# A change to a kernel

A Trainium2 kernel in raw Bass for eight cores. Each change is traced through the code before it is run; then its result is given, and at the end why.

## The inputs

From the reference program:

~~~python
D_MODEL = 1024
BATCH = 1
SEQ = 512
DEPTH = 2
N_MIXERS = 2
N_LAYERS_A = (DEPTH + N_MIXERS - 1) // N_MIXERS
N_LAYERS_B = DEPTH // N_MIXERS
D_FF = 2816
FFN_RESIDUAL_SCALE = 0.5
N_SUBLAYER_NORMS = 6
SGU_DIM = 2 * D_MODEL
SGU_GROUPS = 8
SGU_GROUP_DIM = SGU_DIM // SGU_GROUPS
CHUNK = 128
CONV_DIM = D_MODEL
CONV_WIDTH = 31
EPS = 1e-6
kernel_name = "hybrid_sgu_conformer_conv_macaron"
_drawn_inputs = setup_inputs
def setup_inputs(seed: int = 0) -> dict:
    key = jax.random.key(seed)
    ks = jax.random.split(key, 18)
    f32 = jnp.float32
    nrm = lambda k, shape, scale: (jax.random.normal(k, shape, f32) * scale).astype(f32)
    x = jax.random.normal(ks[0], (BATCH, SEQ, D_MODEL), f32)
    norm_g = 1.0 + nrm(ks[1], (DEPTH, N_SUBLAYER_NORMS, D_MODEL), 0.05)
    ff_w_gate = nrm(ks[2], (DEPTH, 2, D_MODEL, D_FF), D_MODEL ** -0.5)
    ff_w_up = nrm(ks[3], (DEPTH, 2, D_MODEL, D_FF), D_MODEL ** -0.5)
    ff_w_down = nrm(ks[4], (DEPTH, 2, D_FF, D_MODEL), D_FF ** -0.5)
    sgu_w_in = nrm(ks[5], (N_LAYERS_A, D_MODEL, 2 * SGU_DIM), D_MODEL ** -0.5)
    sgu_ln_g = 1.0 + nrm(ks[6], (N_LAYERS_A, SGU_DIM), 0.05)
    sgu_ln_b = nrm(ks[7], (N_LAYERS_A, SGU_DIM), 0.02)
    sgu_w_spatial = nrm(ks[8], (N_LAYERS_A, SGU_GROUPS, CHUNK, CHUNK), CHUNK ** -0.5)
    sgu_b_spatial = 1.0 + nrm(ks[9], (N_LAYERS_A, SGU_GROUPS, CHUNK), 0.1)
    sgu_w_out = nrm(ks[10], (N_LAYERS_A, SGU_DIM, D_MODEL), SGU_DIM ** -0.5)
    conv_w_pw1 = nrm(ks[11], (N_LAYERS_B, D_MODEL, 2 * CONV_DIM), D_MODEL ** -0.5)
    conv_w_dw = nrm(ks[12], (N_LAYERS_B, CONV_WIDTH, CONV_DIM), CONV_WIDTH ** -0.5)
    conv_b_dw = nrm(ks[13], (N_LAYERS_B, CONV_DIM), 0.02)
    conv_ln_g = 1.0 + nrm(ks[14], (N_LAYERS_B, CONV_DIM), 0.05)
    conv_ln_b = nrm(ks[15], (N_LAYERS_B, CONV_DIM), 0.02)
    conv_w_pw2 = nrm(ks[16], (N_LAYERS_B, CONV_DIM, D_MODEL), CONV_DIM ** -0.5)
    return {
        "x": x, "norm_g": norm_g,
        "ff_w_gate": ff_w_gate, "ff_w_up": ff_w_up, "ff_w_down": ff_w_down,
        "sgu_w_in": sgu_w_in, "sgu_ln_g": sgu_ln_g, "sgu_ln_b": sgu_ln_b,
        "sgu_w_spatial": sgu_w_spatial, "sgu_b_spatial": sgu_b_spatial, "sgu_w_out": sgu_w_out,
        "conv_w_pw1": conv_w_pw1, "conv_w_dw": conv_w_dw, "conv_b_dw": conv_b_dw,
        "conv_ln_g": conv_ln_g, "conv_ln_b": conv_ln_b, "conv_w_pw2": conv_w_pw2,
    }
def setup_inputs(seed=0):
    import zlib
    import numpy as np
    out = dict(_drawn_inputs(seed))
    spreads = {}
    factors = {'sgu_ln_b': 6.467, 'conv_ln_b': 5.229}
    for name, (base, spread) in spreads.items():
        noise = np.random.default_rng([zlib.crc32(name.encode()), seed]).standard_normal(out[name].shape)
        drawn = base * np.exp(spread * noise) if base else spread * noise
        out[name] = __import__('jax').numpy.asarray(drawn.astype(out[name].dtype))
    for name, factor in factors.items():
        out[name] = (out[name] * factor).astype(out[name].dtype)
    return out
~~~

## The kernel

This version passes the check below. Parts that the changes do not touch are left out, as marked.

~~~python
from contextlib import ExitStack
import numpy as np
import concourse.bass as bass
from concourse import mybir
F32 = mybir.dt.float32
F32R = mybir.dt.float32r
ACT = mybir.ActivationFunctionType
ALU = mybir.AluOpType
P = 128
CORES = 8
SEQ = 512
D_MODEL = 1024
KT = D_MODEL // P
# ... lines 14 to 17 left out
GROUPS = 8
GD = SGU_DIM // GROUPS
CHUNK = 128
# ... lines 21 to 23 left out
OWN = SEQ // CORES
BEFORE = 32
MID = BEFORE + OWN
SLOTS = 192
BAND = 32
STRIPS = P // BAND
M, L = (0, 1, 2), (1, 2)
X = (4, 5)
XS = slice(BAND * X[0], BAND * (X[-1] + 1))
WIDE = 512
SLABS = 4
PIECE = SLABS * WIDE
HALF = WIDE // 2
Y_WIDE = D_MODEL // STRIPS
# ... lines 38 to 40 left out
QUARTER = HALF // STRIPS
TAIL = TAIL_STEPS * QUARTER
KIND, SUPERS, OUT_BANDS, OUT_CHUNKS, PRE, POST = range(6)
SUBS = [("ffn", [(n, X) for n in FFN_SUPERS], X, (3, 4, 4), 0, 1),
        ("sgu", [((0, 1, 2, 3), X), ((4, 5, 6, 7), M)], M, (4, 4), 2, 3),
        ("ffn", [(n, M) for n in FFN_SUPERS], M, (3, 4, 4), 4, 5),
        ("ffn", [(n, M) for n in FFN_SUPERS], M, (3, 4, 4), 6, 7),
# ... lines 48 to 53 stand in the diff
PIECES = []
for q, sub in enumerate(SUBS):
    PIECES += [("in", q, s, half) for steps, _ in sub[SUPERS] for half in range(2) for s in steps]
    PIECES += [("out", q, j) for j in range(N_OUT[q])]
PLACE = {piece: n for n, piece in enumerate(PIECES)}
RING = 16
SPLIT = PIECES[:PLACE["in", 1, 4, 0]]
# ... lines 61 to 67 left out
        at = slot_of(piece)
# ... lines 69 to 77 left out
SLOT_USERS = slot_users()
# ... lines 79 to 103 left out
    if phase in WHOLE_BANKS and unit in WHOLE_BANKS[phase]:
# ... lines 105 to 115 left out
    steps, bands = SUBS[q][SUPERS][n]
# ... lines 117 to 119 left out
    for q, sub in enumerate(SUBS):
# ... lines 121 to 131 left out
DVE_TAPS, ACT_TAPS, OWN_TAPS = range(0, 11), range(11, 21), range(21, TAPS)
# ... lines 133 to 152 left out
    def at(self, event):
        return self.sem, self.count[event]
    def now(self, event):
        assert self.events[self.raised] == event, (self.events[self.raised], event)
        self.raised += 1
        return self.sem
def build_trunk(nc, x_in, params, spatial, causal, sgu_gain_shift, sgu_bias, weights, out):
    with ExitStack() as ctx:
# ... lines 161 to 165 left out
        def sb(name, shape, dt=F32, at=None):
            n = 4 * int(np.prod(shape[1:]))
            return nc.alloc_sbuf_tensor_at(name, shape, dt, offset=region(n) if at is None else at)
        x_fm = sb("x_fm", [P, KT, SLOTS])
        xs = sb("xs", [P, KT, SLOTS])
        sq = sb("sq", [P, KT, SLOTS])
        add_x = sb("add_x", [P, KT, BAND])
# ... lines 173 to 177 left out
        mid_at = region(4 * max(FT * (2 * P + 2 * BAND), (6 + 3 + 3) * WIDE + ST * MID,
# ... lines 179 to 181 left out
        h_x = sb("h_x", [P, FT, 2 * BAND], at=mid_at + 8 * FT * P)
        h_fm = sb("h_fm", [P, FT, MID], at=mid_at)
        v = sb("v", [P, STRIPS, WIDE], at=mid_at)
        v_x = sb("v_x", [P, len(X), WIDE], at=mid_at + 4 * STRIPS * WIDE)
        u = sb("u", [P, 3, WIDE], at=mid_at + 4 * 6 * WIDE)
        gated = sb("gated", [P, 3, WIDE], at=mid_at + 4 * 9 * WIDE)
        g_fm = sb("g_fm", [P, ST, MID], at=mid_at + 4 * 12 * WIDE)
        conv_in = sb("conv_in", [P, KT, MID], at=mid_at)
        conv_y = sb("conv_y", [P, KT, OWN], at=mid_at + 4 * KT * MID)
        conv_sq = sb("conv_sq", [P, KT, OWN], at=mid_at + 4 * KT * (MID + OWN))
        z_fm = sb("z_fm", [P, KT, OWN], at=mid_at + 4 * KT * (MID + 2 * OWN))
# ... lines 193 to 198 stand in the diff
        ln_inv = sb("ln_inv", [P, OWN], at=ln_at + 4 * OWN)
        gate = sb("gate", [P, 2, HALF])
        h_at = region(4 * 6 * HALF)
        h = sb("h", [P, 6, HALF], at=h_at)
        y = sb("y", [P, 3, Y_WIDE], at=h_at)
        y_w = sb("y_w", [P, D_MODEL], at=h_at + 4 * 2 * Y_WIDE)
        w_mix = sb("w_mix", [P, GROUPS, MID])
        mask = sb("mask", [P, MID])
        w_mix_x = sb("w_mix_x", [P, STRIPS, len(X), 2, BAND])
        w_spatial_x = sb("w_spatial_x", [P, len(X), 2, BAND])
        mask_x = sb("mask_x", [P, len(X), BAND])
# ... lines 210 to 218 left out
        same_token = sb("same_token", [P, BAND])
        par = sb("par", [P, N_PARAM])
        eps = sb("eps", [P, 1])
        four_eps = sb("four_eps", [P, 1])
# ... lines 223 to 226 left out
        y_ms = sb("y_ms", [P, 6])
# ... lines 228 to 246 left out
        bank = [ctx.enter_context(nc.psum_tensor(f"bank{i}", [P, WIDE], F32)) for i in range(8)]
# ... lines 248 to 251 left out
        def col(c):
            return slice(c, c + 1)
        def strip(g):
            return slice(BAND * g, BAND * (g + 1))
        def tokens(band, n=1):
            return slice(BAND * band, BAND * (band + n))
        def gain_row(row):
            return gains[:, row, :].rearrange("p (k o) -> p k o", o=1).broadcast_to([P, KT, BAND])
        def sums(phase, unit):
            return bank[bank_of(phase, unit)]
# ... lines 262 to 269 left out
        def turned_y(phase, band):
            return sums(phase, band)[:, Y_WIDE:2 * Y_WIDE]
# ... lines 272 to 279 left out
        def sem(name):
            return ctx.enter_context(nc.semaphore(name))
# ... lines 282 to 290 left out
        const_ready = Signal(sem("const_ready"), ["eps", "four_eps", "ones", "zero", "ident", "w_mix_x"])
        masked = Signal(sem("masked"), ["whole"] + [(g, n) for g in range(STRIPS) for n in range(len(X))])
        squared = Signal(sem("squared"), [(0, w) for w in (0, 1, "four", "two", "one")]
                         + [(q, unit, w) for q in range(1, len(SUBS)) for unit in (["w"] if q == 1 else []) + list(SUBS[q - 1][OUT_BANDS])
# ... lines 295 to 300 left out
        rooted = Signal(sem("rooted"), [e for q in range(len(SUBS)) for e in [("pre", q)]
                                        + ([("v",), ("vx",)] if is_kind(q, "sgu") else []) + ([("conv", b) for b in range(len(L))] if is_kind(q, "conv") else [])
                                        + ([("post", q, "w")] if q == 0 else []) + [("post", q, band) for band in SUBS[q][OUT_BANDS]]])
        y_w_scaled = Signal(sem("y_w_scaled"), range(2))
        y_scaled = Signal(sem("y_scaled"), out_bands)
        act_tap = Signal(sem("act_tap"), ACT_TAPS)
        conv_act = Signal(sem("conv_act"), [("squares", b) for b in range(len(L))] + [("z", b, k) for b in range(len(L)) for k in range(KT)])
        token_ready = Signal(sem("token_ready"), ["same"])
        lo_done = Signal(sem("lo_done"), hi_done.events)
        x_lo_done = Signal(sem("x_lo_done"), x_hi_done.events)
        xs_first = Signal(sem("xs_first"), range(KT))
        h_lo_done = Signal(sem("h_lo_done"), h_hi_done.events)
        w_step = Signal(sem("w_step"), [("stats", 0), ("stats", 1), "mv", "ms", "inv"] + [("x", k) for k in range(KT)] + ["xs"])
        rows_kept = Signal(sem("rows_kept"), ["rows"])
        made = Signal(sem("made"), [e for e in in_units if not is_kind(e[0][1], "sgu")])
        pre_scaled = Signal(sem("pre_scaled"), range(len(SUBS)))
# ... lines 317 to 323 stand in the diff
        shifted = Signal(sem("shifted"), [(band, n) for band in M for n in range(2)])
        u_step = Signal(sem("u_step"), [(band, w) for band in M for w in ("gain", "shift")])
        mix_step = Signal(sem("mix_step"), [(band, w) for band in M for w in ("mul", "add")])
        dve_tap = Signal(sem("dve_tap"), DVE_TAPS)
        own_tap = Signal(sem("own_tap"), [(j, w) for j in OWN_TAPS for w in ("mul", "add")])
        conv_dve = Signal(sem("conv_dve"), [(w, b) for words in (["sum"], ["mean", "centred"], ["var"], ["inv", "scaled"])
                                            for b in range(len(L)) for w in words])
        used = Signal(sem("used"), PIECES)
        parts_used = Signal(sem("parts_used"), SPLIT_SLABS)
        filled = Signal(sem("filled"), [(phase, band) for phase in BASE for band in bands_of(phase)[:-1] if phase[0] != "mix"])
# ... lines 334 to 336 left out
        y_moment = Signal(sem("y_moment"), out_bands)
        y_turned = Signal(sem("y_turned"), out_bands)
# ... lines 339 to 362 left out
        def complete(phase, band):
            if phase[0] == "mix":
                return mixed.at(band)
            if band not in bands_of(phase):
                return parts_used.at((("in", phase[1], band[1], 1) if phase[0] == "in" else ("out", 0, N_OUT[0] - 1), SLABS - 1))
            if band != bands_of(phase)[-1]:
                return filled.at((phase, band))
            if phase[0] == "out":
                return used.at(("out", phase[1], N_OUT[phase[1]] - 1))
            return used.at(("in", phase[1], SUBS[phase[1]][SUPERS][phase[2]][0][-1], 1))
# ... lines 373 to 398 left out
        def _(sp):
            for n, piece in enumerate(PIECES):
                if n in (0, SLAB_PIECES):
                    half = n // SLAB_PIECES
                    tiles = slice(half * SLABS, (half + 1) * SLABS)
                    sp.dma_start(x_fm[:, tiles, :], x_in[:, tiles, :]).then_inc(x_loaded[half], 16)
# ... lines 405 to 411 left out
                before = SLOT_USERS[piece][0]
                if before is not None and slot_of(piece) >= SPLIT_RING and before in SPLIT_SET:
                    sp.wait_ge(*parts_used.at((before, SLABS - 1)))
                elif before is not None:
                    sp.wait_ge(*used.at(before))
# ... lines 417 to 478 left out
        def _(act):
            act.dma_start(par[:, 0:O_DW_B], params[:, 0:O_DW_B]).then_inc(par_loaded, 16)
            act.preload_act_table(ACT.Sqrt)
            def pre_root_of(q):
                act.wait_ge(*turn_done.at(("stat", q)))
                n = len(PRE_UNITS[q])
                act.activation(pre_root[:, 0:n], turn_bank(("stat", q))[:, 0:n], ACT.Sqrt, scale=1.0 / D_MODEL,
                               bias=eps[:]).then_inc(rooted.now(("pre", q)), 1)
            def function(phase, unit):
# ... lines 488 to 491 left out
                scale = pre_inv[:, pre_column(q, unit)]
                if is_kind(q, "sgu"):
# ... lines 494 to 497 left out
                    act.activation(dst, sums(phase, unit)[:], ACT.Gelu_apprx_tanh, scale=scale).then_inc(func_done.now((phase, unit)), 1)
# ... lines 499 to 503 left out
                act.activation(gated_part(gate[:, i % 2, :], phase, unit), gate_or_up(phase, unit, 0), func,
                               scale=scale).then_inc(func_done.now((phase, unit)), 1)
            def copy_turn(use):
                _, q, n, pair = use
                act.wait_ge(*turn_done.at(use))
                if use in h_hi_done.count:
                    first, many = 2 * pair[0][1], 2 * len(pair)
                    src = turn_bank(use)[:].rearrange("p (k i) -> p k i", i=P)[:, 0:many, :]
                    act.activation(h_hi[:, first:first + many, :], src, ACT.Copy).then_inc(h_hi_done.now(use), 1)
                    return
                if is_kind(q, "sgu"):
                    src = turn_bank(use)[:].rearrange("p (k i) -> p k i", i=BAND)
                    act.activation(g_fm[:, :, tokens(pair[0])], src, ACT.Copy).then_inc(turn_copied.now(use), 1)
                    return
                steps, many = SUBS[q][SUPERS][n][0], len(pair)
# ... lines 519 to 521 left out
                act.activation(dst, src, ACT.Copy).then_inc(turn_copied.now(use), 1)
            def hi(n, between=None):
                piece = SPLIT[n]
                for j in range(SLABS):
# ... lines 526 to 532 left out
                    act.activation(w_part(w_hi, piece)[:, at], raw(piece)[:, at], ACT.Copy).then_inc(hi_done.now((piece, j)), 1)
            def x_hi_of(q, k):
# ... lines 535 to 538 left out
                act.activation(x_hi[:, k, :], x_fm[:, k, 0:P], ACT.Copy, scale=gains[:, SUBS[q][PRE], k:k + 1]).then_inc(x_hi_done.now((q, k)), 1)
            def first_ffn():
# ... lines 541 to 565 left out
                act.preload_act_table(ACT.Sqrt)
                act.wait_ge(*w_step.at("ms"))
                act.activation(w_root[:], w_ms[:], ACT.Sqrt, scale=4.0, bias=four_eps[:]).then_inc(rooted.now(("post", 0, "w")), 1)
                act.wait_ge(*w_step.at("inv"))
                for n in range(2):
                    act.activation(y_w[:, n * WIDE:(n + 1) * WIDE], sums(("out", 0), ("y", n))[:], ACT.Copy,
                                   scale=w_inv[:]).then_inc(y_w_scaled.now(n), 1)
# ... lines 573 to 578 left out
            def output(q):
                ffn = is_kind(q, "ffn")
                phase = ("out", q)
                bands = SUBS[q][OUT_BANDS]
                def root(band):
                    act.wait_ge(*y_moment.at((q, band)))
                    act.activation(post_root[:, col(bands.index(band))], square_root_column(phase, band), ACT.Sqrt,
                                   scale=1.0 if ffn else 1.0 / STRIPS, bias=four_eps[:] if ffn else eps[:]).then_inc(rooted.now(("post", q, band)), 1)
                def scaled(band):
                    pos = bands.index(band)
# ... lines 589 to 598 stand in the diff
                    scaled(band)
                    if q == 0:
                        hi(PLACE["in", 1, X.index(band), 0] + PARTS_AT - 1)
            def scaled_taps():
                act.wait_ge(*turn_copied.at(("turn", 4, 0, pairs(M)[-1])))
                act.wait_ge(conv_loaded, 16)
                for n, j in enumerate(ACT_TAPS):
                    if n >= TAP_SLOTS:
                        act.wait_ge(*tap_added.at(ACT_TAPS[n - TAP_SLOTS]))
                    for k in range(KT):
                        ins = act.activation(tap_act[:, n % TAP_SLOTS, k, :], conv_in[:, k, CONV_AT + j:CONV_AT + j + OWN], ACT.Copy,
                                             scale=dw[:, k, j:j + 1])
                    ins.then_inc(act_tap.now(j), 1)
            act.wait_ge(par_loaded, 16)
            act.wait_ge(*const_ready.at("four_eps"))
            first_ffn()
            for q, sub in enumerate(SUBS):
# ... lines 616 to 619 left out
                if is_kind(q, "sgu"):
                    for s in range(2, 2 * STRIPS - PARTS_AT):
# ... lines 622 to 624 left out
                for n, (steps, bands) in enumerate(sub[SUPERS]):
                    if is_kind(q, "sgu") and n == 1:
                        act.preload_act_table(ACT.Sqrt)
                        act.wait_ge(*v_step.at("mv"))
                        act.activation(v_root[:], v_mv[:, 1:2], ACT.Sqrt, bias=eps[:]).then_inc(rooted.now(("v",)), 1)
                        act.wait_ge(*turn_done.at(("moment", 1)))
                        act.activation(vx_root[:], turn_bank(("moment", 1))[:, 0:len(X)], ACT.Sqrt, scale=1.0 / STRIPS,
                                       bias=eps[:]).then_inc(rooted.now(("vx",)), 1)
# ... lines 633 to 637 left out
                if is_kind(q, "conv"):
# ... lines 639 to 643 left out
                    for b in range(len(L)):
                        act.wait_ge(*conv_dve.at(("var", b)))
                        act.activation(ln_root[:, strip(b)], ln_sum[:, 1, strip(b)], ACT.Sqrt, scale=1.0 / D_MODEL,
                                       bias=eps[:]).then_inc(rooted.now(("conv", b)), 1)
                    act.preload_act_table(ACT.Silu)
                    for b in range(len(L)):
                        act.wait_ge(*conv_dve.at(("scaled", b)))
                        for k in range(KT):
                            act.activation(z_fm[:, k, strip(b)], conv_y[:, k, strip(b)], ACT.Silu, scale=cln_g[:, k:k + 1],
                                           bias=cln_b[:, k:k + 1]).then_inc(conv_act.now(("z", b, k)), 1)
# ... lines 654 to 656 left out
        def _(dve):
            def pre_inverse(q):
                n = len(PRE_UNITS[q])
                dve.wait_ge(*rooted.at(("pre", q)))
                dve.reciprocal(pre_inv[:, 0:n], pre_root[:, 0:n]).then_inc(pre_scaled.now(q), 1)
            def gate_product(phase, unit):
# ... lines 663 to 666 left out
                dve.scalar_tensor_tensor(out=gated_part(h[:, i % 6, :], phase, unit), in0=gate_or_up(phase, unit, 1),
                                         scalar=pre_inv[:, pre_column(phase[1], unit)], in1=gated_part(gate[:, i % 2, :], phase, unit),
                                         op0=ALU.mult, op1=ALU.mult).then_inc(made.now((phase, unit)), 1)
# ... lines 670 to 683 left out
            def x_lo_of(q, k):
                dve.wait_ge(*x_hi_done.at((q, k)))
                dve.scalar_tensor_tensor(out=x_lo[:, k, :], in0=x_fm[:, k, 0:P], scalar=gains[:, SUBS[q][PRE], k:k + 1],
                                         in1=x_hi[:, k, :].bitcast(F32), op0=ALU.mult, op1=ALU.subtract).then_inc(x_lo_done.now((q, k)), 1)
            def h_lo_after(n, i, rest=False):
                uses = [use for use in turns_of(0, n) if use in h_lo_done.count]
                for use in uses[i:] if rest else uses[i:i + 1]:
                    first, many = 2 * use[3][0][1], 2 * len(use[3])
# ... lines 692 to 695 left out
            def first_ffn():
# ... lines 697 to 699 left out
                def of_bands(tiles):
                    for k in tiles:
                        dve.tensor_scalar(xs[:, k, XS], x_fm[:, k, XS], gains[:, SUBS[0][PRE], k:k + 1], None, ALU.mult).then_inc(xs_first.now(k), 1)
# ... lines 703 to 729 left out
            def whole_output():
                for n in range(2):
                    dve.wait_ge(*complete(("out", 0), ("y", n)))
                    dve.bn_stats(out=w_stats[:, n, :], in_=sums(("out", 0), ("y", n))[:]).then_inc(w_step.now(("stats", n)), 1)
                dve.wait_ge(*w_step.at(("stats", 1)))
                dve.bn_aggr(out=w_mv[:], in_=w_stats[:].rearrange("p n s -> p (n s)")).then_inc(w_step.now("mv"), 1)
                dve.wait_ge(*w_step.at("mv"))
                dve.scalar_tensor_tensor(out=w_ms[:], in0=w_mv[:, 0:1], scalar=w_mv[:, 0:1], in1=w_mv[:, 1:2],
                                         op0=ALU.mult, op1=ALU.add).then_inc(w_step.now("ms"), 1)
                dve.wait_ge(*rooted.at(("post", 0, "w")))
                dve.reciprocal(w_inv[:], w_root[:]).then_inc(w_step.now("inv"), 1)
                y_moments(0, X[0])
                for k in range(KT):
# ... lines 743 to 745 left out
                    dve.scalar_tensor_tensor(out=x_fm[:, k, 0:P], in0=turned, scalar=gains[:, SUBS[0][POST], k:k + 1], in1=x_fm[:, k, 0:P],
                                             op0=ALU.mult, op1=ALU.add).then_inc(w_step.now(("x", k)), 1)
# ... lines 748 to 750 left out
                y_moments(0, X[1])
                lo(PLACE["in", 1, 0, 0] + PARTS_AT - 1)
                post_inverse(0, X[1])
                new_x(0, X[0])
                new_x(0, X[1])
# ... lines 756 to 758 left out
                gain = gains[:, SUBS[1][PRE], :].rearrange("p (k o) -> p k o", o=1).broadcast_to([P, KT, MID])
                dve.tensor_tensor(xs[:, :, mid], x_fm[:, :, mid], gain, ALU.mult).then_inc(w_step.now("xs"), 1)
                for s in range(2, 2 * STRIPS - PARTS_AT + 1):
                    lo(PLACE["in", 1, 0, 0] + s + PARTS_AT - 1)
            def y_moments(q, band):
                pos = SUBS[q][OUT_BANDS].index(band)
                dve.wait_ge(*complete(("out", q), band))
                dve.bn_stats(out=y_stats[:, pos, :], in_=sums(("out", q), band)[:, 0:Y_WIDE]).then_inc(y_step.now((q, band, "stats")), 1)
                dve.wait_ge(*y_step.at((q, band, "stats")))
                dve.bn_aggr(out=y_mv[:, pos, :], in_=y_stats[:, pos, :]).then_inc(y_step.now((q, band, "mv")), 1)
                dve.wait_ge(*y_step.at((q, band, "mv")))
                dve.scalar_tensor_tensor(out=y_ms[:, col(pos)], in0=y_mv[:, pos, 0:1], scalar=y_mv[:, pos, 0:1], in1=y_mv[:, pos, 1:2],
                                         op0=ALU.mult, op1=ALU.add).then_inc(y_step.now((q, band, "ms")), 1)
            def post_inverse(q, band):
                pos = SUBS[q][OUT_BANDS].index(band)
                dve.wait_ge(*rooted.at(("post", q, band)))
# ... lines 775 to 803 stand in the diff
                    if 1 <= n < many - 1:
                        new_x(q, bands[n - 1])
                    post_inverse(q, bands[n])
                    if n + 1 < many:
                        y_moments(q, bands[n + 1])
                for band in bands[-2:]:
                    new_x(q, band)
            def v_moments():
                for s in range(STRIPS):
                    dve.wait_ge(*func_done.at((("in", 1, 0), ("w", s))))
                    dve.bn_stats(out=v_stats[:, s, :], in_=v[:, s, :]).then_inc(v_step.now(("stats", s)), 1)
                dve.wait_ge(*v_step.at(("stats", STRIPS - 1)))
                dve.bn_aggr(out=v_mv[:], in_=v_stats[:].rearrange("p n s -> p (n s)")).then_inc(v_step.now("mv"), 1)
                for i, band in enumerate(X):
                    dve.wait_ge(*func_done.at((("in", 1, 0), band)))
                    dve.bn_stats(out=vx_stats[:, i, :], in_=v_x[:, i, :]).then_inc(v_step.now((band, "stats")), 1)
                    dve.wait_ge(*v_step.at((band, "stats")))
                    dve.bn_aggr(out=vx_mv[:, i, :], in_=vx_stats[:, i, :]).then_inc(v_step.now((band, "mv")), 1)
                dve.wait_ge(*rooted.at(("v",)))
                dve.reciprocal(v_inv[:], v_root[:]).then_inc(v_step.now("inv"), 1)
                dve.wait_ge(*v_step.at("inv"))
                for s in range(STRIPS):
                    dve.tensor_scalar(v[:, s, :], v[:, s, :], v_mv[:, 0:1], v_inv[:], ALU.subtract, ALU.mult).then_inc(v_step.now(("norm", s)), 1)
                dve.wait_ge(*turn_done.at(("moment", 0)))
                dve.tensor_scalar(vx_mean[:], turn_bank(("moment", 0))[:, 0:len(X)], 1.0 / STRIPS, None, ALU.mult).then_inc(v_step.now("mean"), 1)
# ... lines 829 to 831 left out
                dve.tensor_tensor(vx_off[:], vx_off[:], vx_off[:], ALU.mult).then_inc(v_step.now("square"), 1)
                dve.wait_ge(*v_step.at("square"))
                dve.tensor_tensor(vx_mv[:, :, 1], vx_mv[:, :, 1], vx_off[:], ALU.add).then_inc(v_step.now("var"), 1)
                shifts(0)
                dve.wait_ge(*rooted.at(("vx",)))
                dve.reciprocal(vx_inv[:], vx_root[:]).then_inc(v_step.now("x_inv"), 1)
                dve.wait_ge(*v_step.at("x_inv"))
                for i, band in enumerate(X):
                    dve.tensor_scalar(v_x[:, i, :], v_x[:, i, :], vx_mean[:, col(i)], vx_inv[:, col(i)], ALU.subtract,
                                      ALU.mult).then_inc(v_step.now((band, "norm")), 1)
            def shifts(band):
                dve.wait_ge(*rows_kept.at("rows"))
                dve.wait_ge(*parts_used.at((SPLIT[-1], SLABS - 1)))
                for n in range(2):
                    at = slice(n * GD, (n + 1) * GD)
                    dve.tensor_scalar(u_shift[:, band, at], sgu_shift[:, at], rowsum[:, band, n:n + 1], s_bias[:, band, n:n + 1], ALU.mult,
                                      ALU.add).then_inc(shifted.now((band, n)), 1)
            def scaled_u(band):
                dve.wait_ge(*func_done.at((("in", 1, 1), band)))
                dve.tensor_tensor(gated[:, band, :], u[:, band, :], sgu_gain[:], ALU.mult).then_inc(u_step.now((band, "gain")), 1)
                dve.wait_ge(*shifted.at((band, 1)))
                dve.tensor_tensor(u[:, band, :], u[:, band, :], u_shift[:, band, :], ALU.mult).then_inc(u_step.now((band, "shift")), 1)
            def gating(band):
                dve.wait_ge(*mixed.at(band))
                dve.wait_ge(*u_step.at((band, "gain")))
                dve.tensor_tensor(gated[:, band, :], sums(("mix", 1), band)[:], gated[:, band, :], ALU.mult).then_inc(mix_step.now((band, "mul")), 1)
                dve.wait_ge(*u_step.at((band, "shift")))
                dve.wait_ge(*mix_step.at((band, "mul")))
                dve.tensor_tensor(gated[:, band, :], gated[:, band, :], u[:, band, :], ALU.add).then_inc(mix_step.now((band, "add")), 1)
            def convolution():
# ... lines 862 to 865 left out
                for n, j in enumerate(OWN_TAPS):
                    dve.tensor_tensor(tap_own[:, n % 2], conv_in[:, :, CONV_AT + j:CONV_AT + j + OWN], tap_weight(j),
                                      ALU.mult).then_inc(own_tap.now((j, "mul")), 1)
                    taken = tap_products(taken, 1)
                    dve.wait_ge(*own_tap.at((j, "mul")))
                    if n:
                        dve.wait_ge(*own_tap.at((OWN_TAPS[n - 1], "add")))
                    before = conv_y[:] if n else dw_b.broadcast_to([P, KT, OWN])
                    dve.tensor_tensor(conv_y[:], tap_own[:, n % 2], before, ALU.add).then_inc(own_tap.now((j, "add")), 1)
                    taken = tap_products(taken, 1)
                dve.wait_ge(*tap_added.at(SUM_ORDER[-1]))
                dve.wait_ge(*own_tap.at((OWN_TAPS[-1], "add")))
                summed = turn_bank(("taps",))[:].rearrange("p (k n) -> p k n", n=OWN)
                for b in range(len(L)):
                    dve.tensor_tensor(conv_y[:, :, strip(b)], summed[:, :, strip(b)], conv_y[:, :, strip(b)], ALU.add).then_inc(conv_dve.now(("sum", b)), 1)
                for b in range(len(L)):
                    channel_sum(0, b, "mean")
                    dve.wait_ge(*conv_dve.at(("mean", b)))
                    dve.scalar_tensor_tensor(out=conv_y[:, :, strip(b)], in0=on_tiles(ln_sum[:, 0, strip(b)]), scalar=-1.0 / D_MODEL,
                                             in1=conv_y[:, :, strip(b)], op0=ALU.mult, op1=ALU.add).then_inc(conv_dve.now(("centred", b)), 1)
                for b in range(len(L)):
                    channel_sum(1, b, "var")
                for b in range(len(L)):
                    dve.wait_ge(*rooted.at(("conv", b)))
                    dve.reciprocal(ln_inv[:, strip(b)], ln_root[:, strip(b)]).then_inc(conv_dve.now(("inv", b)), 1)
                    dve.wait_ge(*conv_dve.at(("inv", b)))
                    dve.tensor_tensor(conv_y[:, :, strip(b)], conv_y[:, :, strip(b)], on_tiles(ln_inv[:, strip(b)]), ALU.mult).then_inc(conv_dve.now(("scaled", b)), 1)
            def channel_sum(n, b, word):
                dve.wait_ge(*turn_done.at(("channels", n, b)))
                tiles = turn_bank(("channels", n, b))[:, 0:HALF].rearrange("p (k i) -> p i k", i=BAND)
                dve.tensor_reduce(ln_sum[:, n, strip(b)], tiles, mybir.AxisListType.X, ALU.add).then_inc(conv_dve.now((word, b)), 1)
            def tap_weight(j):
                return dw[:, :, j:j + 1].broadcast_to([P, KT, OWN])
            def on_tiles(ap):
                return ap.rearrange("p (o n) -> p o n", o=1).broadcast_to([P, KT, BAND])
            def tap_products(first, n):
                last = min(first + n, len(DVE_TAPS))
# ... lines 903 to 936 left out
        def _(pe):
# ... lines 938 to 944 left out
            def wait_sums(phase, band):
                before = stay_before(phase, band)
                if before:
                    pe.wait_ge(*emptied(*before))
            def in_tile(q, n, half, j, band):
                steps, bands = SUBS[q][SUPERS][n]
                phase, k, last = ("in", q, n), SLABS * half + j, band == bands[-1]
# ... lines 952 to 1045 left out
            def turn(use):
                _, q, n, pair = use
                wait_turn_bank(use)
                if is_kind(q, "sgu"):
                    pe.wait_ge(*mix_step.at((pair[0], "add")))
# ... lines 1051 to 1076 left out
            def out_tiles(q, j, band):
                phase, piece = ("out", q), ("out", q, j)
                bands = SUBS[q][OUT_BANDS]
# ... lines 1080 to 1083 left out
                for kk in range(2):
                    kt = 2 * j + kk
                    for g in range(STRIPS):
                        at = kk * D_MODEL + g * Y_WIDE
                        ins = pe.matmul(sums(phase, band)[strip(g), 0:Y_WIDE], out_operand(q, kt, band), raw(piece)[:, at:at + Y_WIDE],
# ... lines 1089 to 1093 left out
            def wait_operand(q, j, band):
                if is_kind(q, "ffn"):
                    n = next(n for n, (steps, _) in enumerate(SUBS[q][SUPERS]) if j in steps)
                    pair = next(pair for pair in turn_pairs(q, n) if band in pair)
                    pe.wait_ge(*turn_copied.at(("turn", q, n, pair)))
                elif is_kind(q, "sgu"):
                    pe.wait_ge(*turn_copied.at(("turn", q, 1, (band,))))
                else:
                    pe.wait_ge(*conv_act.at(("z", band - 1, 2 * j + 1)))
# ... lines 1103 to 1113 stand in the diff
                    ins = pe.transpose(to[:, m], y[:, pos, m * P:(m + 1) * P], ident[:])
                ins.then_inc(y_turned.now((q, band)), 1)
            def v_moment(n):
                use = ("moment", n)
                wait_turn_bank(use)
                pe.wait_ge(*v_step.at("var" if n else (X[-1], "mv")))
                for g in range(STRIPS):
                    ins = pe.matmul(turn_bank(use)[strip(g), 0:len(X)], same_token[:], vx_mv[:, :, n], start=True, stop=True)
                ins.then_inc(turn_done.now(use), 1)
            def mix(to):
                wait_sums(("mix", 1), to)
                if to == 0:
                    pe.wait_ge(*masked.at(masked.events[-1]))
                    pe.wait_ge(*v_step.at(("norm", STRIPS - 1)))
                    pe.wait_ge(*v_step.at((X[-1], "norm")))
                for n in range(2):
                    ins = mix_products(sums(("mix", 1), to), to, n, slice(n * GD, (n + 1) * GD), False)
                ins.then_inc(mixed.now(to), 1)
            def add_taps():
                wait_turn_bank(("taps",))
                for n, j in enumerate(SUM_ORDER):
# ... lines 1135 to 1174 left out
            def first_ffn():
# ... lines 1176 to 1183 left out
                for n, many in enumerate(SUBS[0][OUT_CHUNKS]):
                    pieces = range(at, at + many)
                    at += many
# ... lines 1187 to 1194 left out
                            out_tiles(0, j, band)
                        if at == N_OUT[0] and band == X[0]:
                            whole_back(0)
                            whole_back(1)
                mean_square(0, X[0])
            def first_super(q):
# ... lines 1201 to 1211 stand in the diff
                in_chunk(q, 0, 1, nothing, nothing)
            def first_v(i):
                if i == 0:
                    turn_back(0, X[0])
                    mean_square(0, X[1])
                if i == 1:
                    turn_back(0, X[1])
# ... lines 1219 to 1228 stand in the diff
                    before(pos)
                    if pos >= 1 and len(bands) > 2:
                        mean_square(q, bands[pos - 1])
# ... lines 1232 to 1240 stand in the diff
                    pieces = range(at, at + many)
                    at += many
                    after = first_after if n == 0 else nothing
                    if n == len(SUBS[q][OUT_CHUNKS]) - 1:
                        last_out_chunk(q, pieces, after)
                    else:
# ... lines 1247 to 1287 left out
def slots_of(core):
    chunk, second = divmod(core, 2)
    own = np.arange(core * OWN, (core + 1) * OWN)
    if second:
        before, earlier = own[0] - BEFORE + np.arange(BEFORE), np.arange(chunk * CHUNK, own[0] - BEFORE)
    elif chunk:
        before, earlier = own[0] - BEFORE + np.arange(BEFORE), np.arange((chunk - 1) * CHUNK, own[0] - BEFORE)
    else:
        before, earlier = np.full(BEFORE, -1), np.arange(0)
# ... lines 1297 to 1306 left out
def kernel(x, norm_g, ff_w_gate, ff_w_up, ff_w_down, sgu_w_in, sgu_ln_g, sgu_ln_b, sgu_w_spatial, sgu_b_spatial,
# ... lines 1308 to 1313 left out
    def ffn(i, n):
# ... lines 1315 to 1330 left out
    for core in range(CORES):
# ... lines 1332 to 1342 left out
        bias = np.zeros((MID, GROUPS), b_spatial.dtype)
        mid_there = there[:MID]
        bias[mid_there] = b_spatial[:, slots[:MID][mid_there] % CHUNK].T
# ... lines 1346 to 1354 left out
    tokens = [np.asarray(r.results[core]["out"]).transpose(2, 1, 0) for core in range(CORES)]
    return np.concatenate(tokens).reshape(1, SEQ, D_MODEL)
~~~

## The check

Each version is built for the chip and then run in the instruction-level simulator with its race detector on. The run must end, and the outputs must be finite and agree with the reference within bounds. A version can fail by a data race, a semaphore race, a deadlock, NaN or inf, wrong values, a read of memory that it has not written, or a refusal by the build. The simulator fills memory that was never written with NaN and refuses most reads of bytes that still belong to an earlier tile.

## Change 1, to the kernel above

~~~diff
--- before.py
+++ after.py
@@ -48,6 +48,8 @@
         ("conv", [((0, 1, 2, 3), M)], L, (4,), 8, 9),
         ("ffn", [(n, L) for n in FFN_SUPERS], L, (4, 3, 2, 1, 1), 10, 11)]
 LAST = len(SUBS) - 1
+LATE = tuple(q for q, sub in enumerate(SUBS) if sub[OUT_BANDS] == L)
+LATE_BANKS = (4, 5)
 N_IN = [sum(len(steps) for steps, _ in sub[SUPERS]) for sub in SUBS]
 N_OUT = [sum(sub[OUT_CHUNKS]) for sub in SUBS]
 FIRST_ROW = [sum(2 * N_IN[p] + N_OUT[p] for p in range(q)) for q in range(len(SUBS))]
@@ -193,6 +195,9 @@
         taps_at = mid_at + 4 * KT * (MID + 3 * OWN)
         tap_dve = sb("tap_dve", [P, TAP_SLOTS, KT, OWN], at=taps_at)
         tap_act = sb("tap_act", [P, TAP_SLOTS, KT, OWN], at=taps_at + 4 * TAP_SLOTS * KT * OWN)
+        add_late = sb("add_late", [P, len(L), KT, BAND], at=taps_at)
+        late_root = sb("late_root", [P, len(L), BAND], at=taps_at + 4 * len(L) * KT * BAND)
+        late_inv = sb("late_inv", [P, len(L), BAND], at=taps_at + 4 * len(L) * (KT + 1) * BAND)
         ln_at = taps_at + 8 * TAP_SLOTS * KT * OWN
         ln_sum = sb("ln_sum", [P, 2, OWN], at=ln_at + 8 * OWN)
         ln_root = sb("ln_root", [P, OWN], at=ln_at)
@@ -317,7 +322,7 @@
         y_step = Signal(sem("y_step"), [(q, band, w) for q, band in out_bands for w in ("stats", "mv", "ms")])
         post_scaled = Signal(sem("post_scaled"), out_bands)
         x_step = Signal(sem("x_step"), [(q, band, w) for q, band in out_bands
-                                        for w in ("gain", "x") + (("xs",) if q < LAST else ())])
+                                        for w in ("gain",) + (("scale",) if q in LATE else ()) + ("x",) + (("xs",) if q < LAST else ())])
         v_step = Signal(sem("v_step"), [("stats", s) for s in range(STRIPS)] + ["mv"] + [(band, w) for band in X for w in ("stats", "mv")]
                         + ["inv"] + [("norm", s) for s in range(STRIPS)] + ["mean", "off", "square", "var", "x_inv"]
                         + [(band, "norm") for band in X])
@@ -589,10 +594,24 @@
                     act.wait_ge(*post_scaled.at((q, band)))
                     act.activation(y[:, pos, :], sums(phase, band)[:, 0:Y_WIDE], ACT.Copy,
                                    scale=post_inv[:, col(pos)]).then_inc(y_scaled.now((q, band)), 1)
-                if q == LAST:
-                    for step in (root, scaled):
+                def copied(band):
+                    act.wait_ge(*complete(phase, band))
+                    act.activation(y[:, bands.index(band), :], sums(phase, band)[:, 0:Y_WIDE], ACT.Copy).then_inc(y_scaled.now((q, band)), 1)
+                def late_root_of(band):
+                    pos = bands.index(band)
+                    act.wait_ge(*y_moment.at((q, band)))
+                    act.activation(late_root[:, pos], bank[LATE_BANKS[pos]][:, 0:BAND], ACT.Sqrt,
+                                   scale=1.0 if ffn else 1.0 / STRIPS, bias=four_eps[:] if ffn else eps[:]).then_inc(rooted.now(("post", q, band)), 1)
+                if q in LATE:
+                    if q == LAST:
                         for band in bands:
-                            step(band)
+                            copied(band)
+                        for band in bands:
+                            late_root_of(band)
+                        return
+                    for band in bands:
+                        copied(band)
+                        late_root_of(band)
                     return
                 for band in bands:
                     root(band)
@@ -775,29 +794,42 @@
                 dve.reciprocal(post_inv[:, col(pos)], post_root[:, col(pos)]).then_inc(post_scaled.now((q, band)), 1)
             def new_x(q, band):
                 at = tokens(band)
-                if q == LAST and band != SUBS[q][OUT_BANDS][0]:
-                    dve.wait_ge(*x_step.at((q, SUBS[q][OUT_BANDS][0], "x")))
                 dve.wait_ge(*y_turned.at((q, band)))
                 dve.tensor_tensor(add_x[:], turned_y(("out", q), band).rearrange("p (k i) -> p k i", i=BAND), gain_row(SUBS[q][POST]),
                                   ALU.mult).then_inc(x_step.now((q, band, "gain")), 1)
                 dve.wait_ge(*x_step.at((q, band, "gain")))
                 dve.tensor_tensor(x_fm[:, :, at], x_fm[:, :, at], add_x[:], ALU.add).then_inc(x_step.now((q, band, "x")), 1)
+                next_operand(q, band)
+            def next_operand(q, band):
+                at = tokens(band)
                 if q < LAST:
                     dve.wait_ge(*x_step.at((q, band, "x")))
                     dve.tensor_tensor(xs[:, :, at], x_fm[:, :, at], gain_row(SUBS[q + 1][PRE]), ALU.mult).then_inc(x_step.now((q, band, "xs")), 1)
+            def late_x(q, band):
+                at, pos = tokens(band), SUBS[q][OUT_BANDS].index(band)
+                dve.wait_ge(*y_turned.at((q, band)))
+                dve.tensor_tensor(add_late[:, pos], turned_y(("out", q), band).rearrange("p (k i) -> p k i", i=BAND), gain_row(SUBS[q][POST]),
+                                  ALU.mult).then_inc(x_step.now((q, band, "gain")), 1)
+                dve.wait_ge(*rooted.at(("post", q, band)))
+                dve.reciprocal(late_inv[:, pos], late_root[:, pos]).then_inc(post_scaled.now((q, band)), 1)
+                dve.wait_ge(*x_step.at((q, band, "gain")))
+                dve.wait_ge(*post_scaled.at((q, band)))
+                dve.tensor_tensor(add_late[:, pos], add_late[:, pos], on_tiles(late_inv[:, pos]), ALU.mult).then_inc(x_step.now((q, band, "scale")), 1)
+                dve.wait_ge(*x_step.at((q, band, "scale")))
+                dve.tensor_tensor(x_fm[:, :, at], x_fm[:, :, at], add_late[:, pos], ALU.add).then_inc(x_step.now((q, band, "x")), 1)
+                next_operand(q, band)
             def output(q):
                 bands = SUBS[q][OUT_BANDS]
                 many = len(bands)
                 if q == LAST:
-                    for step in (y_moments, post_inverse, new_x):
+                    for step in (y_moments, late_x):
                         for band in bands:
                             step(q, band)
                     return
-                if many == 2:
+                if q in LATE:
                     for band in bands:
                         y_moments(q, band)
-                        post_inverse(q, band)
-                        new_x(q, band)
+                        late_x(q, band)
                     return
                 y_moments(q, bands[0])
                 for n in range(many):
@@ -1103,11 +1135,17 @@
             def mean_square(q, band):
                 pe.wait_ge(*y_step.at((q, band, "ms")))
                 pos = SUBS[q][OUT_BANDS].index(band)
+                if q in LATE:
+                    pe.matmul(bank[LATE_BANKS[pos]][:, 0:BAND], y_ms[:, col(pos)].broadcast_to([P, P]), same_token[:], start=True,
+                              stop=True).then_inc(y_moment.now((q, band)), 1)
+                    return
                 for g in range(STRIPS):
                     ins = pe.matmul(square_root_column(("out", q), band)[strip(g)], same_token[:], y_ms[:, col(pos)], start=True, stop=True)
                 ins.then_inc(y_moment.now((q, band)), 1)
             def turn_back(q, band):
                 pe.wait_ge(*y_scaled.at((q, band)))
+                if q in LATE:
+                    pe.wait_ge(*y_step.at((q, band, "stats")))
                 pos = SUBS[q][OUT_BANDS].index(band)
                 to = turned_y(("out", q), band).rearrange("p (g m i) -> p m g i", g=STRIPS, i=BAND)
                 for m in range(2):
@@ -1201,11 +1239,10 @@
                 bands = SUBS[q - 1][OUT_BANDS]
                 *_, before, last = bands
                 def middle():
-                    if len(bands) > 2:
-                        turn_back(q - 1, before)
+                    turn_back(q - 1, last if q - 1 in LATE else before)
                     mean_square(q - 1, last)
                 def after(pos):
-                    if pos == 0:
+                    if pos == 0 and q - 1 not in LATE:
                         turn_back(q - 1, last)
                 in_chunk(q, 0, 0, middle, after)
                 stat(q)
@@ -1219,10 +1256,10 @@
             def last_out_chunk(q, pieces, before):
                 bands = SUBS[q][OUT_BANDS]
                 def middle(pos, n):
-                    if len(bands) == 2 and q != LAST and pos == 1 and n == 1:
+                    if q in LATE and q != LAST and pos == 1 and n == 0:
+                        turn_back(q, bands[0])
+                    if q in LATE and q != LAST and pos == 1 and n == 1:
                         mean_square(q, bands[0])
-                    if len(bands) == 2 and q != LAST and pos == 1 and n == 2:
-                        turn_back(q, bands[0])
                     if pos >= 2 and n == len(pieces) // 2 - 1:
                         turn_back(q, bands[pos - 2])
                 def after(pos):
@@ -1232,9 +1269,8 @@
                 out_chunk(q, pieces, middle, after)
                 if q == LAST:
                     for band in bands:
+                        turn_back(q, band)
                         mean_square(q, band)
-                    for band in bands:
-                        turn_back(q, band)
             def out_chunks(q, first_after):
                 at = 0
                 for n, many in enumerate(SUBS[q][OUT_CHUNKS]):
~~~

### Trace

1. The hunks in order.
 - Constants: `LATE` and `LATE_BANKS = (4, 5)`.
 - SBUF: `add_late`, `late_root`, `late_inv` at `taps_at`.
 - `x_step` gains a "scale" event for late sublayers.
 - ScalarE `output`: `copied` and `late_root_of` replace `root` and `scaled` for late q.
 - VectorE: `next_operand` split out; `late_x` added; `output` reordered; one wait in `new_x` removed.
 - TensorE `mean_square`: writes bank 4 or 5, columns 0:32. `turn_back` waits for "stats".
 - TensorE `first_super`, `last_out_chunk` and the final loop: `turn_back` moves ahead of `mean_square`.

2. Membership. Sublayers with `OUT_BANDS == L` are q=4 (conv) and q=5 (last ffn), so `LATE = (4, 5)` and `LAST = 5`. Bands 1 and 2 have pos 0 and 1.

3. SBUF. `add_late` is 2*8*32*4 = 2048 bytes, and the other two are 256 bytes each: 2560 bytes from `taps_at`, at offsets 0, 2048 and 2304. `taps_at` is `mid_at` + 4*8*288 = 9216. Does `h_fm` of q=5 reach there? FT = 2816/128 = 22, so it ends at 22*96*4 = 8448. It does not. The tap pair is 4096*TAP_SLOTS bytes, so one slot already covers 2560.

4. Could a tap product still be unread when these buffers are written? `late_root` follows `y_moment` and `add_late` follows `y_turned`, both raised by TensorE after its tap sums. The Trainium skill's TensorE page says matmuls complete in program order, so those increments cover the tap reads. Between q=4 and q=5, VectorE has passed `x_step` "x" of q=4 before its q=5 statistics, which precede the new `late_root` writes.

5. Arithmetic. The old product put a column per strip: sum over p of `same_token[p, i]*y_ms[p]`. The new call has stationary `y_ms[:, col(pos)].broadcast_to([P, P])` and moving `same_token` [128, 32], so every partition m receives that same sum at column i. The root keeps its scale and bias. `turned_y` is [channel, (k i)], so `on_tiles(late_inv[:, pos])`, [128, 8, 32], meets the right token. Scaling after the transpose equals scaling before it. The operands are fp32 in SBUF and the output lies in one bank, which is legal.

6. First writes. `add_late` is written by "gain", awaited before "scale". `late_root` is written by ScalarE and awaited through `rooted`; `late_inv` is awaited through `post_scaled`; the final add awaits "scale". Each read has its writer.

7. Event order for q=4.
 - TensorE finishes band 1, then runs pos 1: n=0 calls `turn_back(4, 1)`, n=1 calls `mean_square(4, 1)`. The chunk has 4 pieces, so both trips occur. Band 2 follows in `middle` of `first_super(5)`.
 - ScalarE runs copied 1, root 1, copied 2, root 2.
 - VectorE runs moments 1, late_x 1, moments 2, late_x 2.
 - Events are raised as 1 then 2 in `y_scaled`, `y_turned`, `y_moment`, `rooted` and `post_scaled`. "gain", "scale", "x", "xs" match the `x_step` list.

8. Event order for q=5. TensorE runs turn 1, mean 1, turn 2, mean 2; ScalarE copies 1 and 2, then takes roots 1 and 2; VectorE does both moments, then both `late_x`. Is there a cycle? `turn_back` needs only the copy and "stats", and these need only `complete`. There is none.

9. Removed wait. `new_x` held the second last-sublayer band behind the first band's "x" because both used `add_x`. `late_x` has a slot per pos, so nothing is overwritten. The `y` slots alias `h`: the copy awaits the final output matmul, which follows the transposes of `h`, and VectorE reaches the q=5 `h` writes only after its `y_turned` waits.

10. Banks 4 and 5. Could `mean_square` destroy an open accumulation or meet another reader there? The bodies of `bank_of`, `BASE` and `turn_bank` are left out, so the owners at q=4 and at the first q=5 super cannot be listed. At the kernel's end no accumulation remains. This stays a risk.

11. The output banks. `copied` does `act.wait_ge(*complete(phase, band))`, then reads `sums(phase, band)[:, 0:Y_WIDE]`. `y_moments` does `dve.wait_ge(*complete(("out", q), band))`, then `bn_stats` on `sums(("out", q), band)[:, 0:Y_WIDE]`. Both read 256 fp32 columns on all 128 partitions of one bank. Does anything order them?

12. For q=4 band 1 both wait on the same `filled` event; for band 2 both wait on `used` of the last output piece. `copied` awaits no `y_step`, and `y_moments` awaits no `y_scaled`. Formerly the chain was `bn_stats` → "ms" → `y_moment` → `rooted` → `post_scaled` → `scaled`, so the ScalarE read came after the VectorE read. That chain is what the change removed.

13. Does a read against a read matter? The Trainium skill's PSUM page states that two engines on one bank and quadrant at the same time raise `PSUM_COLLISION`, naming a ScalarE read with a VectorE read, and that colliding readers mostly get wrong data. The release is common to both engines, so overlap is likely. For q=5 the pattern repeats for both bands.

14. Does the new wait in `turn_back` help? `pe.wait_ge(*y_step.at((q, band, "stats")))` and the `y_scaled` wait keep the TensorE write into columns 256:512 behind both reads. They place nothing between the two reads.

15. The other readers. `late_x` reads `turned_y` after `y_turned`, which is behind the copy and the statistics. `late_root_of` reads bank 4 or 5, apart from the `turned_y` banks if those differ. The Sqrt table was needed at this point by `root` already.

16. Weighing. Data flow, event order and slots hold. The unordered ScalarE and VectorE reads of each late output bank exist on every schedule and are met first at q=4 band 1; the hidden owners of banks 4 and 5 come second. The forecast is a bank conflict, with the doubt that the detector may ignore a pair of reads.

Verdict before the run: it fails with a data race (chance of passing: 42 in 100).

### Result

The version failed with a data race.

~~~text
PsumBankConflict: PSUM bank conflict (core 0): Activation READ(bank0) and the earlier DVE READ(bank0) both use PSUM bank 0, partitions 0-31, and nothing orders them: the earlier instruction is DVE instruction #413 and engine Activation is only synchronized with DVE instructions through #412.
Prior Instruction I-2336 : DVE BNStats wait:S[filled]>=28 out=[dt.float32@y_stats_101_set:[[36, 128], [1, 6]]] in=[dt.float32@bank0_set:[[512, 128], [1, 256]]]  update:S[y_step]++1
Current Instruction I-1450 : ACT Activation wait:S[filled]>=28 out=[dt.float32@y_80_set:[[768, 128], [1, 256]]] in=[dt.float32@bank0_set:[[512, 128], [1, 256]], 0, 1, 0] func=ActivationFunctionType.Copy  update:S[y_scaled]++1
~~~

## Trying a fix

Steps 11 and 12 found this fault. I-2336 is `bn_stats` and I-1450 is the copy in `copied`, for q=4 band 1; both carry `S[filled]>=28` on bank0. Activation is synchronized only through DVE #412, one short of #413. The copy has to await "stats", for both late sublayers.

~~~diff
--- before.py
+++ after.py
@@ -596,4 +596,5 @@
                                    scale=post_inv[:, col(pos)]).then_inc(y_scaled.now((q, band)), 1)
                 def copied(band):
+                    act.wait_ge(*y_step.at((q, band, "stats")))
                     act.wait_ge(*complete(phase, band))
                     act.activation(y[:, bands.index(band), :], sums(phase, band)[:, 0:Y_WIDE], ACT.Copy).then_inc(y_scaled.now((q, band)), 1)
~~~

"stats" is raised by `bn_stats` itself, so the copy starts after that read is complete, for each late band. No cycle arises: `y_moments` awaits `complete` alone, and for q=4 the first `late_x` needs only the first copy, turn and root. No count changes. The remaining doubt is banks 4 and 5, whose other owners stand in left-out lines; a conflict there may have been hidden. Chance of passing: 77 in 100.

The patched version passed the check.

The run confirms the added order and found no further conflict; the patched version was not run on a chip. The patch cures the fault. It gives up the overlap of copy and `bn_stats`, and at q=4 it also puts the copy of band 2 behind the waits of `late_x` of band 1, which VectorE passes before the `bn_stats` of band 2. The `complete` wait in `copied` and the "stats" wait in `turn_back` are now redundant. "`y_moments` awaits `complete` alone" is false: it has `dve.wait_ge(*y_step.at((q, band, "stats")))` and a "mv" wait too, though both come after its `bn_stats`. "For q=4 band 1" is likely, since no sublayer is printed.

## Why change 1 failed

The deciding rule, that reads of one bank and quadrant by two engines conflict unless something orders them, comes from the message and the Trainium skill's PSUM page. Before the change `scaled` waited on `post_scaled`, whose chain went back to the statistics. A chip would be harmed if the reads overlap: that page measures a collision error, mostly with wrong data for the readers. This kernel on a chip: not run.

The trace in hindsight. The forecast was right, and steps 11 to 13 decided it. The message fits q=4 band 1: a wait on `filled`, which is raised only for a band that is not its phase's last, then a `Copy` into `y`. It does not print the sublayer, and q=5 band 1 has the same form.

Step 9 holds: the `y_turned` waits it names are those of q=4 in `late_x`, which put the q=5 `h` writes behind the last reads of the q=4 slots of `y`, while the q=5 copies come after the `h` writes, as the step's other half says.

Step 10 rested on left-out lines. The patched version keeps banks 4 and 5 for `mean_square` and passed, so that doubt is settled for the simulator only. The doubt in step 16, that the detector may ignore a pair of reads, is settled: it reports them.

To carry over. When a change replaces a read of a PSUM bank that sat behind a long chain of waits by one released directly by the producer, look for any access by another engine to that bank and quadrant that nothing now orders against it, for instance one released by the same event, and count a read against a read as a conflict.
